# A change to a kernel

A Trainium2 kernel in raw Bass. Each change is traced through the code before it is run; then its result is given, and at the end why.

## The inputs

From the reference program:

~~~python
D_MODEL = 1024
BATCH = 1
SEQ = 512
DEPTH = 1
N_META = 16
BLOCK_Q = 128
A_HEADS = 8
A_HEAD_DIM = 64
A_WIDTH = A_HEADS * A_HEAD_DIM
IDX_HEADS = 8
IDX_DIM = 64
TOPK_MAX = 256
B_HEADS = 8
B_NOPE = 64
B_ROPE = 32
B_V = 64
B_WIDTH = B_HEADS * B_V
Q_LORA = 256
KV_LORA = 128
ROPE_THETA = 10000.0
REL_BUCKETS = 32
REL_MAX_DIST = 128
D_MIX = A_WIDTH + B_WIDTH
IN_SPLITS = (
    A_WIDTH,
    A_WIDTH,
    A_WIDTH,
    A_WIDTH,
    IDX_HEADS * IDX_DIM,
    IDX_DIM,
    IDX_HEADS,
    Q_LORA,
    KV_LORA,
    B_ROPE,
    B_WIDTH,
)
D_IN = sum(IN_SPLITS)
IN_OFFSETS = tuple(int(v) for v in np.cumsum(IN_SPLITS)[:-1])
ALPHA = (2.0 * DEPTH) ** 0.25
BETA = (8.0 * DEPTH) ** -0.25
LN_EPS = 1e-5
RMS_EPS = 1e-6
NEG = float(np.finfo(np.float32).min)
kernel_name = "hymba_dsa_mla_deepnorm"
_drawn_inputs = setup_inputs
def setup_inputs(seed: int = 0) -> dict:
    key = jax.random.key(seed)
    ks = jax.random.split(key, 16)
    f32 = jnp.float32
    nrm = lambda k, shape: jax.random.normal(k, shape, dtype=f32)
    return {
        "x": nrm(ks[0], (BATCH, SEQ, D_MODEL)),
        "meta_tokens": nrm(ks[1], (N_META, D_MODEL)),
        "ln_emb_g": 1.0 + 0.02 * nrm(ks[2], (D_MODEL,)),
        "ln_emb_b": 0.02 * nrm(ks[3], (D_MODEL,)),
        "w_in": nrm(ks[4], (DEPTH, D_MODEL, D_IN)) * D_MODEL ** -0.5,
        "w_uq": nrm(ks[5], (DEPTH, Q_LORA, B_HEADS * (B_NOPE + B_ROPE))) * Q_LORA ** -0.5,
        "q_norm_g": 1.0 + 0.02 * nrm(ks[6], (DEPTH, Q_LORA)),
        "w_ukv": nrm(ks[7], (DEPTH, KV_LORA, B_HEADS * (B_NOPE + B_V))) * KV_LORA ** -0.5,
        "kv_norm_g": 1.0 + 0.02 * nrm(ks[8], (DEPTH, KV_LORA)),
        "rel_bias": 0.2 * nrm(ks[9], (REL_BUCKETS, A_HEADS)),
        "w_out": nrm(ks[10], (DEPTH, D_MIX, D_MODEL)) * (D_MIX ** -0.5) * BETA,
        "ln_post_g": 1.0 + 0.02 * nrm(ks[11], (DEPTH, D_MODEL)),
        "ln_post_b": 0.02 * nrm(ks[12], (DEPTH, D_MODEL)),
    }
def setup_inputs(seed=0):
    import zlib
    import numpy as np
    out = dict(_drawn_inputs(seed))
    spreads = {}
    factors = {'ln_emb_g': 2.732,
     'ln_emb_b': 2.824,
     'q_norm_g': 8.0,
     'kv_norm_g': 8.0,
     'rel_bias': 8.0,
     'ln_post_g': 2.829,
     'ln_post_b': 2.887}
    for name, (base, spread) in spreads.items():
        noise = np.random.default_rng([zlib.crc32(name.encode()), seed]).standard_normal(out[name].shape)
        drawn = base * np.exp(spread * noise) if base else spread * noise
        out[name] = __import__('jax').numpy.asarray(drawn.astype(out[name].dtype))
    for name, factor in factors.items():
        out[name] = (out[name] * factor).astype(out[name].dtype)
    return out
~~~

## The kernel

This version passes the check below. Parts that the changes do not touch are left out, as marked.

~~~python
import math
from contextlib import ExitStack
import concourse.bass as bass
import concourse.mybir as mybir
import numpy as np
F32 = mybir.dt.float32
F32R = mybir.dt.float32r
BF16 = mybir.dt.bfloat16
ALU = mybir.AluOpType
ACT = mybir.ActivationFunctionType
AX_X = mybir.AxisListType.X
P = 128
D = 1024
DC = D // P
META = 16
NQ = 512
T = META + NQ
QT = NQ // P
TILES = [(4, META), (0, P), (1, P), (2, P), (3, P)]
HEADS = 8
HD = 64
PAIRS = HEADS // 2
ROPE = 32
QL = 256
KVL = 128
TOPK = 128
PICKED = TOPK - META
ROUNDS = PICKED // 8
SWAP = [*range(16, 32), *range(16)]
BUCKETS = 32
ALPHA = 2.0 ** 0.25
LN_EPS = 1e-5
RMS_EPS = 1e-6
SCALE_A = HD ** -0.5
SCALE_B = (HD + ROPE) ** -0.5
SCALE_W = HEADS ** -0.5
MASKED = float(2.0 ** 100)
FUTURE = -1e38
TAKEN = -3.4e38
QA, KA, VA, GA, QI, KI, WI, CQ, CKV, KPE, GB = 0, 512, 1024, 1536, 2048, 2560, 2624, 2632, 2888, 3016, 3048
CHUNKS = [(128 * j, min(128, T - 128 * j)) for j in range(5)]
KEYS = [r if j < QT else 2 * r for j, (t0, r) in enumerate(CHUNKS)]
NK = [META + 128 * (i + 1) for i in range(QT)]
POFF = [0, 144, 416, 816]
PW = 1344
SOFF = [800, 0, 1024, 272]
UNITS = [[3, 1, 0], [2]]
CO = [0, 512, 912, 1184, 1328]
IOFF = [896, 1024, 512, 0]
IW = 1280
VECW = 656
RING = 4
RAW = 3
BLOCKS = [("cq", 0), ("cq", 1), ("ckv", 0), ("kk", 0), ("qi", 0), ("qi", 1), ("gate", 0), ("gate", 1), ("qi", 2),
# ... lines 55 to 59 left out
EXTRA = [("out", 4), ("out", 5)]
NB = {b: n for n, b in enumerate(BLOCKS)}
UPQ = [(("uv", 0), 4), (("uqk", 2), 0), (("uqk", 2), 2), (("uqk", 2), 4)]
UPK = [(("uv", 0), 6), (("uv", 0), 7), (("uqk", 2), 6), (("uqk", 2), 7)]
SLOT, PREV = [], []
# ... lines 65 to 74 left out
LOW_BY_DVE = [b in (("out", 0), ("out", 2), ("out", 4)) for b in BLOCKS]
FIRST_BLOCKS = 2
GAIN_BY_DVE = [u % 2 == 1 for u in range(DC)]
def last_reader(b):
    kind, n = BLOCKS[b]
    return {"ckv": ("ckv", 0, 1), "kk": ("kk", 0, 1),
            "uqpe": ("qpe", 1, 0), "uv": ("kn", 1, 1), "uqk": ("kn", 3, 1), "va": ("va", n // 2, 4),
            "ka": ("ka", n, 1), "out": ("out", n, 3)}.get(kind, (kind, n, 0))
def schedule():
    order, loaded = [], [0]
    def need(block, extra=0):
        while loaded[0] < len(BLOCKS) and (loaded[0] <= NB[block] or extra):
            prev = PREV[loaded[0]]
            if (prev is not None and ("J",) + last_reader(prev) not in order
                    or BLOCKS[loaded[0]] in EXTRA and ("S", 2 * HEADS - 1) not in order):
                assert loaded[0] > NB[block], (block, BLOCKS[prev])
                break
            extra -= loaded[0] > NB[block]
            order.append(("W", loaded[0]))
            loaded[0] += 1
    def job(kind, n=0, m=0, extra=1):
        block = {"cq": ("cq", 1), "ckv": ("ckv", 0), "kk": ("kk", 0), "qpe": ("uqpe", 0), "uv": ("uv", 0),
                 "qn": UPQ[n % PAIRS][0], "kn": UPK[n % PAIRS][0], "va": ("va", 2 * n + 1)}.get(kind, (kind, n))
        need(block)
        order.append(("J", kind, n, m))
        need(block, extra)
# ... lines 101 to 120 left out
    def pick(count):
        for _ in range(min(count, len(halves))):
            order.append(("TOPK", *halves.pop(0)))
# ... lines 124 to 223 left out
    for half in range(2):
# ... lines 225 to 241 left out
ORDER = schedule()
JOBS = [s[1:] for s in ORDER if s[0] == "J"]
NJ = {j: n for n, j in enumerate(JOBS)}
LAST_PIECES = [(0, 448), (448, 832), (832, D)]
TAIL = min(n for n, j in enumerate(JOBS) if j[0] == "out" and j[1] >= 4)
FRONT = range(NJ["uv", 0, 0], NJ["va", 0, 0] + 1)
def bank_of(j):
    if j in FRONT:
        n = (0, 2, 3, 1)[(j - FRONT[0]) % 4]
        return n if n >= 2 else (FRONT[0] + n) % 2
    if JOBS[j] == ("ckv", 0, 0):
        return 3
    if j >= TAIL:
        n = (j - TAIL) % 4
        return n if n >= 2 else (TAIL + n) % 2
    return j % 2
BANK = [bank_of(j) for j in range(len(JOBS))]
PRIOR = [max([i for i in range(j) if BANK[i] == BANK[j]], default=None) for j in range(len(JOBS))]
EMPTY = {"cq": (1, 0), "ckv": (1, 0), "kk": (4, 2), "qi": (1, 1), "gate": (1, 0), "qpe": (0, 2), "uv": (1, 0),
         "qn": (1, 1), "kn": (1, 1), "va": (1, 0), "qa": (2, 2), "ka": (4, 4), "out": (0, 1), "tq": (2, 0)}
BY_ACT, BY_DVE = [0], [0]
# ... lines 263 to 265 left out
BLOCK_OF = {"cq": lambda n, m: [("cq", 0), ("cq", 1)], "ckv": lambda n, m: [("ckv", 0)],
# ... lines 267 to 269 left out
MIXED = [s[1] for s in ORDER if s[0] == "MIX"]
LAST_JOB = [NJ[last_reader(_b)] for _b in range(len(BLOCKS))]
LAST_IN_JOB = max(n for n, j in enumerate(JOBS) if j[0] not in ("out", "tq"))
DROP_ROUNDS = (P - PICKED) // 8
TOPK_HALF = [lambda r: (3,), lambda r: (0, 1, 2) if r < DROP_ROUNDS else (1, 2)]
def topk_count(r, half):
    return 2 * sum(len(TOPK_HALF[half](n)) for n in range(r))
def build(nc, x, meta, ln_emb_g, ln_emb_b, rel_bias, ln_post_g, ln_post_b, weights, gains, onehot, cos_t,
          sin_t, out):
    vec_dram = nc.dram_tensor("bias_vector", (HEADS, VECW), F32, kind="Internal").ap()
    bias_dram = nc.dram_tensor("bias_by_distance", (HEADS, P, VECW), F32, kind="Internal").ap()
    ctx = ExitStack()
    with ctx:
        def sb(name, shape, dt=F32, into=None):
            return (into or ctx).enter_context(nc.sbuf_tensor(name, shape, dt))
        def sem(name):
            return ctx.enter_context(nc.semaphore(name))
        res = sb("res", [P, QT, D])
        hh = sb("hh", [P, DC, T], F32R)
        hl = sb("hl", [P, DC, T], F32R)
        raw = sb("raw", [P, RAW, DC, P])
        wh = sb("wh", [P, DC, RING * P], F32R)
# ... lines 292 to 312 left out
        mv = sb("mv", [P, 5, 2])
        rstd = sb("rstd", [P, 5])
        nmr = sb("nmr", [P, 5])
# ... lines 316 to 319 left out
        gain = sb("gain", [P, 2 * DC + 3])
        gcol, bcol = gain[:, 0:DC], gain[:, DC:2 * DC]
        rb = sb("rb", [BUCKETS, HEADS])
# ... lines 323 to 353 left out
        x_meta = pt[0:META, 1, 0:D]
        emb_g, emb_b = pt[:, 0, 0:D], pt[:, 1, 0:D]
        post_g, post_b = pr[:, 0, 0:D], pr[:, 1, 0:D]
        oh_sb = iw[0:BUCKETS, 0:VECW]
        vec_sb = mix[0:HEADS, 0:2, :].rearrange("p a n -> p (a n)")[:, 0:VECW]
        drop_back = bass.AP(drop[:, :].tensor, drop[:, :].offset + P - 1, [drop[:, :].ap[0], [-1, P]])
        ps_s = ctx.enter_context(nc.psum_tensor("ps_s", [P, 1536], F32))
        ps_t = ctx.enter_context(nc.psum_tensor("ps_t", [P, 1024], F32))
        ps_o = ctx.enter_context(nc.psum_tensor("ps_o", [P, 512], F32))
        ps_j = ctx.enter_context(nc.psum_tensor("ps_j", [P, 2, 512], F32))
        x_in = [sem(f"x_in{t}") for t in range(5)]
        par_in = sem("par_in")
        emb_in = sem("emb_in")
        tab_in = sem("tab_in")
        oh_in = sem("oh_in")
        raw_in = [sem(f"raw_in{s}") for s in range(RAW)]
        vec_out = sem("vec_out")
        rep_out = sem("rep_out")
# ... lines 372 to 375 left out
        made = sem("made")
        w_low = sem("w_low")
        w_low_dve = sem("w_low_dve")
        w_high = sem("w_high")
        w_high_dve = sem("w_high_dve")
        w_high_pool = sem("w_high_pool")
        w_first_act = sem("w_first_act")
        xn_dve = sem("xn_dve")
        xn_act = sem("xn_act")
        center = sem("center")
        first_in = [sem(f"first_in{b}") for b in range(FIRST_BLOCKS)]
        scaled = sem("scaled")
        res_done = sem("res_done")
# ... lines 389 to 395 left out
        h_high = sem("h_high")
        h_high_act = sem("h_high_act")
        shift = sem("shift")
        y_pool = sem("y_pool")
        h_low = sem("h_low")
# ... lines 401 to 405 left out
        vec_mm = sem("vec_mm")
# ... lines 407 to 445 left out
        def hbank(c):
            return (ps_s[:, 512:1024], ps_o[:, :], ps_t[:, 512:1024], ps_s[:, 1024:1536])[c % 4]
        def unit(u):
            i, a = u % 4, u // 4
            return (2 * i, 2 * i + 1), slice(META + 256 * a, META + 256 * a + 256)
        def ibank(h, u):
            w = (512, 512, 256)[u]
            if h % 2 == 0:
                return ps_s[:, 512 * u:512 * u + w]
            return ps_o[:, 0:w] if u == 2 else ps_t[:, 512 * u:512 * u + w]
        def job_bank(j):
            if BANK[j] >= 2:
                return ps_t[:, 512 * BANK[j] - 1024:512 * BANK[j] - 512]
            return ps_j[:, BANK[j], :]
        def vec_bank(n):
            return (ps_s[0:HEADS, 0:512], ps_t[0:HEADS, P:P + VECW - 512])[n]
        def mixed(low_, c):
            if c < 4:
                return (hl if low_ else hh)[:, c, 0:NQ]
            return (mbl if low_ else mbh)[:, c - 4, :]
        def cells(buf, b):
            kind = BLOCKS[b][0]
            rows = 4 if kind == "uqpe" else DC
            cols = {"kk": HD + ROPE + HEADS}.get(kind, P)
            return buf[:, 0:rows, 0:cols]
        def raw_of(b):
            return cells(raw[:, b % RAW, :, :], b)
        def ring_of(high, b):
            buf, slot = (wh if high else wl), SLOT[b]
            if slot >= RING:
                buf, slot = (wxh if high else wxl), slot - RING
            return cells(buf[:, :, slot * P:slot * P + P], b)
        def low_made(eng, b):
            eng.wait_ge(w_low, max(LOW_BY_DVE[:b + 1].count(False), FIRST_BLOCKS) + 4 - FIRST_BLOCKS)
            if any(LOW_BY_DVE[:b + 1]):
                eng.wait_ge(w_low_dve, LOW_BY_DVE[:b + 1].count(True))
        def slot_free(eng, b):
            if PREV[b] is not None:
                eng.wait_ge(job_mm, LAST_JOB[PREV[b]] + 1)
            if SLOT[b] >= RING:
                eng.wait_ge(s_min, 8 * HEADS)
        def high_made(eng, b):
            if b == FIRST_BLOCKS:
                eng.wait_ge(w_high_pool, 3)
            else:
                eng.wait_ge(w_high, b - FIRST_BLOCKS)
        def low_part(eng, b, done):
            high_made(eng, b)
            slot_free(eng, b)
            eng.tensor_tensor(ring_of(False, b), raw_of(b), ring_of(True, b).bitcast(F32),
                              ALU.subtract).then_inc(done, 1)
        def high_part(act, b):
            act.wait_ge(raw_in[b % RAW], 16 * (b // RAW + 1))
            slot_free(act, b)
            act.activation(ring_of(True, b), raw_of(b), ACT.Copy).then_inc(w_high, 1)
        def q_free(act, kind, n):
            if kind == "qi" and n >= 2:
                act.wait_ge(i_mm, 3 * (n - 1))
            if kind == "qa":
                act.wait_ge(i_mm, 3 * PAIRS)
                if n >= 2:
                    act.wait_ge(s_mm, 2 * (HEADS + 2 * n - 2))
        def k_free(act, n):
            if n:
                act.wait_ge(s_mm, 2 * (HEADS + 2 * n))
            else:
                act.wait_ge(s_mm, 2 * HEADS)
                act.wait_ge(job_mm, NJ["kn", PAIRS - 1, 1] + 1)
                act.wait_ge(rope_t, 2)
                act.wait_ge(low_dve, 3)
                act.wait_ge(kp, 5)
                act.wait_ge(qpe_in, 32 * PAIRS)
        block = ctx.enter_context(nc.Block())
        @block.sync
        def _(sp):
            sp.dma_start(x_meta, meta).then_inc(x_in[4], 16)
            def tile_in(t):
                sp.dma_start(res[:, t, :], x[0, t * P:(t + 1) * P, :]).then_inc(x_in[t], 16)
            tile_in(0)
            tile_in(1)
            sp.dma_start(gain[:, :], gains).then_inc(par_in, 16)
            sp.dma_start(rb[:, :], rel_bias).then_inc(par_in, 16)
            sp.dma_start(oh_sb, onehot).then_inc(oh_in, 16)
            tile_in(2)
            for half in range(2):
                c = slice(4 * half, 4 * half + 4)
                for b in range(FIRST_BLOCKS):
                    sp.dma_start(raw[:, b, c, :], weights[b, :, c, :]).then_inc(raw_in[b] if half else first_in[b], 16)
                if half == 0:
                    tile_in(3)
            for b in range(FIRST_BLOCKS, len(BLOCKS)):
                if b >= RAW:
                    low_made(sp, b - RAW)
                sp.dma_start(raw_of(b), cells(weights[b], b)).then_inc(raw_in[b % RAW], 16)
                if b == 5:
                    sp.dma_start(cos_sb[:, :], cos_t).then_inc(tab_in, 16)
                    sp.dma_start(sin_sb[:, :], sin_t).then_inc(tab_in, 16)
                if b == 3:
                    sp.wait_ge(x_t, 1)
                    sp.dma_start(emb_g, ln_emb_g.partition_broadcast(P)).then_inc(emb_in, 16)
                    sp.dma_start(emb_b, ln_emb_b.partition_broadcast(P)).then_inc(emb_in, 16)
            sp.wait_ge(job_mm, NJ["tq", 2 * HEADS - 1, 0] + 1)
            sp.dma_start(post_g, ln_post_g[0].partition_broadcast(P)).then_inc(post_in, 16)
            sp.dma_start(post_b, ln_post_b[0].partition_broadcast(P)).then_inc(post_in, 16)
            for t in range(QT - 1):
                sp.wait_ge(y_pool, t + 1)
                sp.dma_start(out[0, t * P:(t + 1) * P, :], res[:, t, :]).then_inc(y_out, 16)
            for n in (0, 2):
                a, b = LAST_PIECES[n]
                sp.wait_ge(y_done, n + 1)
                sp.dma_start(out[0, NQ - P:NQ, a:b], res[:, QT - 1, a:b]).then_inc(y_out, 16)
            sp.wait_ge(y_out, 16 * (QT + 2))
        @block.gpsimd
        def _(pool):
# ... lines 560 to 577 left out
                                   pattern=[[-1, 144]], channel_multiplier=1).then_inc(made, 1)
            def first_low(n):
                c = slice(2 * n, 2 * n + 2)
                pool.tensor_tensor(wl[:, c, 0:2 * P].rearrange("p c (b n) -> p b c n", b=2), raw[:, 0:2, c, :],
                                   wh[:, c, 0:2 * P].rearrange("p c (b n) -> p b c n", b=2).bitcast(F32),
                                   ALU.subtract).then_inc(w_low, 1)
            pool.wait_ge(w_first_act, 1)
            pool.wait_ge(w_high_dve, 1)
            first_low(0)
            first_low(1)
            for b in range(FIRST_BLOCKS):
                pool.wait_ge(raw_in[b], 16)
                pool.tensor_copy(wh[:, 4:8, b * P:b * P + P], raw[:, b, 4:8, :]).then_inc(w_high_pool, 1)
            pool.wait_ge(w_high_pool, 2)
            first_low(2)
            first_low(3)
            pool.wait_ge(raw_in[2], 16)
            pool.tensor_copy(ring_of(True, 2), raw_of(2)).then_inc(w_high_pool, 1)
            for stage, *arg in ORDER:
                if stage == "W":
                    if arg[0] > 1 and not LOW_BY_DVE[arg[0]]:
                        low_part(pool, arg[0], w_low)
                elif stage == "RES":
# ... lines 601 to 603 left out
                    if arg[0] % 2 == 0:
                        pool.tensor_tensor(res[:, t, :], res[:, t, :], emb_g, ALU.mult).then_inc(res_done, 1)
                    else:
                        pool.wait_ge(res_done, 2 * t + 1)
                        pool.tensor_tensor(res[:, t, :], res[:, t, :], emb_b, ALU.add).then_inc(res_done, 1)
                elif stage == "KPE":
                    k0, k1 = k_b[HD:HD + ROPE, 0, :], k_b[HD:HD + ROPE, 1, :]
# ... lines 611 to 613 left out
                    pool.wait_ge(tab_in, 32)
                    pool.tensor_tensor(k1, k1, cos_sb[HD:HD + ROPE, :], ALU.mult).then_inc(kp, 1)
                    pool.tensor_tensor(k0, k0, sin_sb[HD:HD + ROPE, :], ALU.mult).then_inc(kp, 1)
                    pool.wait_ge(kp, 3)
                    pool.tensor_tensor(k0, k0, k1, ALU.add).then_inc(kp, 1)
# ... lines 619 to 626 left out
                elif stage == "R":
                    g = arg[0]
                    k = g % 2
                    for n, i in enumerate(UNITS[0] + UNITS[1]):
                        a = pr[:, k, POFF[i]:POFF[i] + NK[i]]
                        if n in (0, 3):
                            pool.wait_ge(r_done, 2 * g + (1 if n == 0 else 2))
                        pool.tensor_scalar(a, a, rden[:, k, n:n + 1], 1.0, ALU.mult, ALU.mult).then_inc(scaled, 1)
                    pool.wait_ge(scaled, 4 * g + 4)
                    if g == 0:
# ... lines 637 to 660 left out
        def _(act):
            def spread_bias(h):
                src = bass.AP(bias_dram.tensor, h * P * VECW, [[VECW - 1, P], [1, T]])
                if h >= 4:
                    act.wait_ge(folded, QT * (h - 3))
                act.dma_start(bias[:, h % 4, :], src).then_inc(bias_in[h], 16)
            def deviation(n):
                t, r = TILES[n]
                act.wait_ge(stats, n + 1)
                act.activation(rstd[0:r, t:t + 1], mv[0:r, t, 1:2], ACT.Sqrt, bias=eps_ln[0:r, 0:1]).then_inc(root, 1)
            def negative(n):
                t = TILES[n][0]
                act.activation(nmr[:, t:t + 1], mv[:, t, 0:1], ACT.Copy, scale=-1.0).then_inc(center, 1)
            def normal(n, need):
                t, r = TILES[n]
                src = x_meta if t == 4 else res[:, t, :]
                act.wait_ge(shift, need)
                if n > 2:
                    act.wait_ge(center, 2 * n - 5)
                    act.activation(nmr[:, t:t + 1], nmr[:, t:t + 1], ACT.Copy, scale=rstd[:, t:t + 1]).then_inc(center, 1)
                    act.wait_ge(center, 2 * n - 4)
                act.activation(src, src, ACT.Identity, bias=nmr[0:r, t:t + 1],
                               scale=rstd[0:r, t:t + 1]).then_inc(xn_act, 1)
            def gains_of(u):
                act.wait_ge(x_t, u + 2)
                for n, c in enumerate(unit(u)[0]):
                    half = hbank(u)[:, 256 * n:256 * n + 256]
                    act.activation(half, half, ACT.Identity, bias=bcol[:, c:c + 1],
                                   scale=gcol[:, c:c + 1]).then_inc(h_aff_act, 1)
            def high(u):
                chunks, s = unit(u)
                if GAIN_BY_DVE[u]:
                    act.wait_ge(h_aff, 2 * GAIN_BY_DVE[:u + 1].count(True))
                else:
                    act.wait_ge(h_aff_act, 2 * GAIN_BY_DVE[:u + 1].count(False))
                act.activation(hh[:, chunks[0]:chunks[1] + 1, s], hbank(u).rearrange("p (c n) -> p c n", c=2),
                               ACT.Copy).then_inc(h_high, 1)
            deviation(0)
            normal(0, 2)
            deviation(1)
            normal(1, 4)
            deviation(2)
            act.wait_ge(first_in[0], 16)
            act.activation(wh[:, 0:4, 0:P], raw[:, 0, 0:4, :], ACT.Copy).then_inc(w_first_act, 1)
            act.wait_ge(par_in, 32)
            gains_of(0)
            high(0)
            deviation(3)
            negative(3)
            high(1)
            gains_of(2)
            high(2)
            normal(3, 6)
            deviation(4)
            negative(4)
            high(3)
            normal(4, 7)
            gains_of(4)
            high(4)
            high(5)
            gains_of(6)
            high(6)
            high(7)
            for stage, *arg in ORDER:
# ... lines 725 to 727 left out
                elif stage == "J":
# ... lines 729 to 733 left out
                    if kind == "cq":
                        act.activation(cq_t[:, n, :], bank, ACT.Copy).then_inc(job_act, 1)
                        act.wait_ge(job_act, BY_ACT[j + 1])
                        act.activation(cqh[:, n, :], cq_t[:, n, :], ACT.Square).then_inc(sq_high, 1)
                    elif kind == "ckv":
                        s = slice(264 * m, 264 * m + 264)
                        act.activation(ckv_t[:, s], bank[:, 0:264], ACT.Copy).then_inc(job_act, 1)
                        act.wait_ge(job_act, BY_ACT[j + 1])
                        act.activation(ckh[:, s], ckv_t[:, s], ACT.Square).then_inc(sq_high, 1)
                    elif kind == "kk":
                        for v in range(2):
                            act.activation(ki[HD * v:HD * v + HD, 0, 264 * m:264 * m + 264], bank[0:HD, 0:264],
                                           ACT.Copy).then_inc(job_act, 1)
                        act.activation(k_b[HD:HD + ROPE, 1, 264 * m:264 * m + 264], bank[HD:HD + ROPE, 0:264],
                                       ACT.Copy).then_inc(job_act, 1)
                        a, b = (META, 0) if m == 0 else (0, 264 - META)
                        act.activation(wit[:, b:b + 264 - a], bank[HD + ROPE:HD + ROPE + HEADS, a:264],
                                       ACT.Copy).then_inc(job_act, 1)
                    elif kind == "qi":
                        q_free(act, kind, n)
                        act.activation(qs[:, n % 2, 0, :], bank, ACT.Copy, scale=SCALE_A).then_inc(job_act, 1)
                    elif kind == "qa":
                        q_free(act, kind, n)
# ... lines 757 to 863 left out
                elif stage == "TP":
# ... lines 865 to 867 left out
                    if g >= 2:
                        act.wait_ge(o_mm, g // 2)
                    act.activation(pt[:, k, 0:512], ps_t[:, 0:512], ACT.Copy).then_inc(t_act, 1)
                elif stage == "MIX":
                    c = arg[0]
# ... lines 873 to 875 left out
                    else:
                        act.wait_ge(o_mm, PAIRS)
                    act.activation(mixed(False, c), mix[:, c, :], ACT.Copy).then_inc(mix_h, 1)
                elif stage == "LNB":
                    t = arg[0]
                    act.wait_ge(stats, 5 + t + 1)
                    act.activation(rstd[:, t:t + 1], mv[:, t, 1:2], ACT.Sqrt, bias=eps_ln[:, 0:1]).then_inc(root, 1)
                    if t == QT - 1:
                        a, b = LAST_PIECES[1]
                        act.wait_ge(y_done, 2)
                        act.dma_start(out[0, NQ - P:NQ, a:b], res[:, t, a:b]).then_inc(y_out, 16)
                    if t < QT - 1:
                        act.wait_ge(centred, 2 * t + 2)
                        act.wait_ge(shift, 7 + t + 1)
                        y = res[:, t, :]
                        act.activation(y, y, ACT.Identity, scale=rstd[:, t:t + 1]).then_inc(xn_done, 1)
        @block.vector
        def _(dve):
            dve.memset(eps_ln[:, :], LN_EPS).then_inc(eps, 1)
            dve.memset(eps_rms[:, :], RMS_EPS).then_inc(eps, 1)
            dve.wait_ge(eps, 2)
            def stat(n, half):
                t, r = TILES[n]
                src = x_meta if t == 4 else res[:, t, :]
                if half == 0:
                    dve.wait_ge(x_in[t], 16)
                dve.bn_stats(st[0:r, t, half, :], src[0:r, 512 * half:512 * half + 512]).then_inc(bn_s, 1)
                if half == 1:
                    dve.wait_ge(bn_s, 2 * n + 2)
                    dve.bn_aggr(mv[0:r, t, :], st[0:r, t, :, :].rearrange("p a b -> p (a b)")).then_inc(stats, 1)
            def inverse(n, done):
                t, r = TILES[n]
                dve.wait_ge(root, n + 1)
                dve.reciprocal(rstd[0:r, t:t + 1], rstd[0:r, t:t + 1]).then_inc(shift, 1)
                dve.wait_ge(shift, done)
                if n < 2:
                    dve.scalar_tensor_tensor(out=nmr[0:r, t:t + 1], in0=mv[0:r, t, 0:1], scalar=-1.0,
                                             in1=rstd[0:r, t:t + 1], op0=ALU.mult, op1=ALU.mult).then_inc(shift, 1)
                elif n == 2:
                    for x in (0, 512):
                        part = res[:, t, x:x + 512]
                        dve.tensor_scalar(part, part, mv[:, t, 0:1], rstd[:, t:t + 1], ALU.subtract,
                                          ALU.mult).then_inc(xn_dve, 1)
            def gains_of(u):
                dve.wait_ge(x_t, u + 2)
                for n, c in enumerate(unit(u)[0]):
                    half = hbank(u)[:, 256 * n:256 * n + 256]
                    dve.tensor_scalar(half, half, gcol[:, c:c + 1], bcol[:, c:c + 1], ALU.mult,
                                      ALU.add).then_inc(h_aff, 1)
            def low(u):
                chunks, s = unit(u)
                dve.wait_ge(h_high, u + 1)
                c = slice(chunks[0], chunks[1] + 1)
                dve.tensor_tensor(hl[:, c, s], hbank(u).rearrange("p (c n) -> p c n", c=2), hh[:, c, s].bitcast(F32),
                                  ALU.subtract).then_inc(h_low, 1)
            stat(0, 0)
            stat(0, 1)
            stat(1, 0)
            inverse(0, 1)
            stat(1, 1)
            stat(2, 0)
            inverse(1, 3)
            stat(2, 1)
            stat(3, 0)
            inverse(2, 5)
            stat(3, 1)
            dve.wait_ge(first_in[1], 16)
            dve.tensor_copy(wh[:, 0:4, P:2 * P], raw[:, 1, 0:4, :]).then_inc(w_high_dve, 1)
            dve.wait_ge(par_in, 32)
            gains_of(1)
            stat(4, 0)
            inverse(3, 6)
            stat(4, 1)
            low(0)
            gains_of(3)
            low(1)
            inverse(4, 7)
            low(2)
            low(3)
            pm = ps_t[:, 0:P].rearrange("p (c n) -> p c n", c=DC)
            dve.wait_ge(x_t, 1)
            dve.tensor_tensor(pm, pm, gcol[:, :].unsqueeze(2).broadcast_to((P, DC, META)), ALU.mult).then_inc(meta_s, 1)
            dve.wait_ge(meta_s, 1)
            dve.tensor_tensor(pm, pm, bcol[:, :].unsqueeze(2).broadcast_to((P, DC, META)), ALU.add).then_inc(meta_s, 1)
            dve.wait_ge(meta_s, 2)
# ... lines 961 to 972 left out
            for stage, *arg in ORDER:
# ... lines 974 to 976 left out
                elif stage == "J":
# ... lines 978 to 982 left out
                    if kind == "cq":
                        dve.wait_ge(job_act, BY_ACT[j + 1])
                        dve.tensor_tensor(cq_sq[:, n, :], cq_t[:, n, :], cq_t[:, n, :], ALU.mult).then_inc(squared, 1)
                        dve.wait_ge(squared, 2 * n + 1)
                        dve.wait_ge(sq_high, n + 1)
# ... lines 988 to 1182 left out
                elif stage == "LNA":
                    t = arg[0]
                    dve.wait_ge(job_dve, BY_DVE[NJ["out", 5, t] + 1])
                    if t < QT - 1:
                        dve.bn_stats(st[:, t, 0, :], res[:, t, 0:512]).then_inc(bn_s, 1)
                    else:
                        for n in range(2):
                            dve.bn_stats(st4[:, n, :], res[:, t, 256 * n:256 * n + 256]).then_inc(bn_s, 1)
                elif stage == "LNQ":
                    dve.wait_ge(job_dve, BY_DVE[NJ["out", 6, QT - 1] + 1])
                    dve.bn_stats(st4[:, 2, :], res[:, QT - 1, 512:768]).then_inc(bn_s, 1)
                elif stage == "LNB" and arg[0] < QT - 1:
                    t = arg[0]
                    dve.wait_ge(job_dve, BY_DVE[NJ["out", 7, t] + 1])
                    dve.bn_stats(st[:, t, 1, :], res[:, t, 512:1024]).then_inc(bn_s, 1)
                    dve.wait_ge(bn_s, 10 + 2 * t + 2)
                    dve.bn_aggr(mv[:, t, :], st[:, t, :, :].rearrange("p a b -> p (a b)")).then_inc(stats, 1)
                    dve.wait_ge(post_in, 32)
                    dve.wait_ge(stats, 5 + t + 1)
                    for n in range(2):
                        y = res[:, t, 512 * n:512 * n + 512]
                        dve.scalar_tensor_tensor(out=y, in0=y, scalar=mv[:, t, 0:1], in1=post_g[:, 512 * n:512 * n + 512],
                                                 op0=ALU.subtract, op1=ALU.mult).then_inc(centred, 1)
                    dve.wait_ge(root, 8 + t + 1)
                    dve.reciprocal(rstd[:, t:t + 1], rstd[:, t:t + 1]).then_inc(shift, 1)
                elif stage == "LNB":
                    t = QT - 1
                    dve.wait_ge(job_dve, BY_DVE[NJ["out", 7, t] + 1])
                    dve.bn_stats(st4[:, 3, :], res[:, t, 768:1024]).then_inc(bn_s, 1)
                    dve.wait_ge(bn_s, 10 + 2 * t + 4)
                    dve.bn_aggr(mv[:, t, :], st4[:, :, :].rearrange("p a b -> p (a b)")).then_inc(stats, 1)
                    dve.wait_ge(post_in, 32)
                    dve.wait_ge(stats, 5 + QT)
                    for n in range(2):
                        y = res[:, t, 512 * n:512 * n + 512]
                        dve.scalar_tensor_tensor(out=y, in0=y, scalar=mv[:, t, 0:1], in1=post_g[:, 512 * n:512 * n + 512],
                                                 op0=ALU.subtract, op1=ALU.mult).then_inc(ln_s, 1)
                    dve.wait_ge(root, 8 + t + 1)
                    dve.reciprocal(rstd[:, t:t + 1], rstd[:, t:t + 1]).then_inc(shift, 1)
                    dve.wait_ge(shift, 7 + QT)
                    dve.wait_ge(ln_s, 2)
                    for a, b in LAST_PIECES:
                        y = res[:, t, a:b]
                        dve.scalar_tensor_tensor(out=y, in0=y, scalar=rstd[:, t:t + 1], in1=post_b[:, a:b],
                                                 op0=ALU.mult, op1=ALU.add).then_inc(y_done, 1)
        @block.tensor
        def _(pe):
            def busy(count):
                for _ in range(count):
                    pe.transpose(ps_j[:, 1, 0:P], ident[:, :], ident[:, :])
            pe.wait_ge(made, 2)
            busy(30)
            pe.wait_ge(xn_act, 1)
            for c in range(DC):
                last = pe.transpose(ps_t[:, c * META:(c + 1) * META], x_meta[:, c * P:(c + 1) * P],
                                    ident[0:META, 0:META])
            last.then_inc(x_t, 1)
            pe.wait_ge(oh_in, 16)
            pe.wait_ge(par_in, 32)
            for n, (a, b) in enumerate([(0, 512), (512, VECW)]):
                pe.matmul(vec_bank(n), rb[:, :], oh_sb[:, a:b], start=True, stop=True).then_inc(vec_mm, 1)
            def spread(u):
                chunks, s = unit(u)
                if u >= 4:
                    pe.wait_ge(h_low, u - 3)
                for n, c in enumerate(chunks):
                    for k in range(2):
                        a = 256 * n + P * k
                        last = pe.transpose(hbank(u)[:, a:a + P], res[:, 2 * (u // 4) + k, c * P:(c + 1) * P], ident[:, :])
                last.then_inc(x_t, 1)
            def high(u, between=None):
                chunks, s = unit(u)
                a = 256 * (u // 4)
                if u % 4 < 2:
                    pe.wait_ge(w_first_act, 1)
                    pe.wait_ge(w_high_dve, 1)
                else:
                    pe.wait_ge(w_high_pool, 2)
                pe.wait_ge(h_high, u + 1)
                for c in chunks:
                    for k in range(2):
                        pe.matmul(ps_j[:, k, a:a + 256], wh[:, c, k * P:k * P + P], hh[:, c, s], start=c == 0, stop=False,
                                  skip_group_check=True)
                if between is not None:
                    low(between)
                pe.wait_ge(w_low, u % 4 + 1)
                for c in chunks:
                    for k in range(2):
                        pe.matmul(ps_j[:, k, a:a + 256], wl[:, c, k * P:k * P + P], hh[:, c, s], start=False, stop=False,
                                  skip_group_check=True)
            def low(u):
                chunks, s = unit(u)
                a = 256 * (u // 4)
                pe.wait_ge(h_low, u + 1)
                for k in range(2):
                    for c in chunks:
                        last = pe.matmul(ps_j[:, k, a:a + 256], wh[:, c, k * P:k * P + P], hl[:, c, s], start=False,
                                         stop=c == DC - 1, skip_group_check=True)
                    if u == DC - 1:
                        last.then_inc(job_mm, 1)
            busy(6)
            pe.wait_ge(xn_act, 2)
            pe.wait_ge(xn_dve, 1)
            spread(0)
            spread(1)
            pe.wait_ge(xn_dve, 2)
            spread(2)
            spread(3)
            high(0)
            high(1)
            low(0)
            high(2, 1)
            high(3)
            pe.wait_ge(xn_act, 4)
            spread(4)
            spread(5)
            low(2)
            spread(6)
            low(3)
            spread(7)
            high(4)
            low(4)
            high(5)
            low(5)
            high(6)
# ... lines 1308 to 1310 left out
            pe.wait_ge(meta_s, 4)
            def passes(dst, weights, states, rows, flip=False, ready=None, part=(True, True)):
                (wa, wb), (ha, hb) = weights, states
                n, count = 0, 3 * len(rows)
                for r in rows:
                    if ready:
                        ready(r)
                    for w, h in ((wa, ha), (wa, hb), (wb, ha)):
                        a, b = (h(r), w(r)) if flip else (w(r), h(r))
                        last = pe.matmul(dst, a, b, start=n == 0 and part[0], stop=n == count - 1 and part[1])
                        n += 1
                return last
            def both(high, low_, f):
                return (lambda r: f(high, r)), (lambda r: f(low_, r))
            def output_part(n, m, start, end):
                high, low_, s = wh, wl, SLOT[NB["out", n]] * P
                if s >= RING * P:
                    high, low_, s = wxh, wxl, s - RING * P
                base = 4 if n < 4 else 0
                def ready(i):
                    pe.wait_ge(mix_h, MIXED.index(base + i) + 1)
                    pe.wait_ge(mix_l, MIXED.index(base + i) + 1 + int(base == 0 and i >= 2))
                dst = job_bank(NJ["out", n, m])[:, 0:256].rearrange("p (a n) -> p a n", a=2)
                return passes(dst, both(high, low_, lambda x, i: x[:, 2 * i:2 * i + 2, s:s + P]),
                              both(False, True, lambda x, i: mixed(x, base + i)[:, m * P:m * P + P]), range(start, end),
                              flip=True, ready=ready if n in (0, 4, 5) and m == 0 else None, part=(start == 0, end == 4))
            def bank_free(j):
                if j < FRONT[0] and BANK[j] >= 2:
                    pe.wait_ge(h_low, DC)
                elif BANK[j] >= 2 and (PRIOR[j] is None or PRIOR[j] < FRONT[0]):
                    pe.wait_ge(i_add, 4 * HEADS)
                elif BANK[j] >= 2 and j >= TAIL > PRIOR[j]:
                    pe.wait_ge(t_act, 2 * HEADS)
                    pe.wait_ge(t_dve, 2 * HEADS)
                elif PRIOR[j] is not None:
                    pe.wait_ge(job_act, BY_ACT[PRIOR[j] + 1])
                    if BY_DVE[PRIOR[j] + 1]:
                        pe.wait_ge(job_dve, BY_DVE[PRIOR[j] + 1])
# ... lines 1349 to 1557 left out
        elif kind in ("uqpe", "uv", "uqk"):
# ... lines 1559 to 1576 left out
def tables():
    half = BUCKETS // 2
    k = np.arange(VECW)
    dist = np.maximum(np.where(k <= T, NK[-1] - P - k, NK[-1] - P + VECW - k), 0)
    far = half + (np.log(np.maximum(dist, 1).astype(np.float32) / np.float32(half))
                  / np.float32(math.log(128 / half)) * np.float32(BUCKETS - half)).astype(np.int32)
    bucket = np.where(dist < half, dist, np.minimum(far, BUCKETS - 1))
    onehot = (np.arange(BUCKETS)[:, None] == bucket[None, :]).astype(np.float32)
    freq = np.float32(10000.0) ** (-np.arange(0, ROPE, 2, dtype=np.float32) / np.float32(ROPE))
    ang = np.arange(T, dtype=np.float32)[None, :] * freq.astype(np.float32)[:, None]
    cos, sin = np.cos(ang), np.sin(ang)
    return onehot, np.tile(np.concatenate([cos, cos]), (4, 1)), np.tile(np.concatenate([-sin, sin]), (4, 1))
NAMES = ["x", "meta_tokens", "ln_emb_g", "ln_emb_b", "rel_bias", "ln_post_g", "ln_post_b"]
def kernel(**inputs):
# ... lines 1591 to 1600 left out
    args = [nc.dram_tensor(n, a.shape, mybir.dt.from_np(a.dtype), kind="ExternalInput").ap()
            for n, a in arrays.items()]
    out = nc.dram_tensor("out", (1, NQ, D), F32, kind="ExternalOutput").ap()
# ... lines 1604 to 1607 left out
~~~

## The check

Each version is built for the chip and then run in the instruction-level simulator with its race detector on. The run must end, and the outputs must be finite and agree with the reference within bounds. A version can fail by a data race, a semaphore race, a deadlock, NaN or inf, wrong values, a read of memory that it has not written, or a refusal by the build. The simulator fills memory that was never written with NaN and refuses most reads of bytes that still belong to an earlier tile. The race detector takes semaphore waits and drains, with what follows from them, as order. Queue order serves between TensorE's matmuls and transposes, except in the row-tile case below; on another engine it does not order a compute instruction's write after an earlier compute instruction's read, whatever the distance. It also counts as data races, when nothing orders them, two engines on one PSUM bank and 32-partition quadrant, reads included; two matmuls from different row tiles of one tiling mode into one bank and quadrant; and two Pool instructions in which different Q7 cores both read or both write the same 16 partitions, the cores being counted from each operand's start partition. A wait on an engine's compute instruction covers its earlier compute instructions. Most reads of SBUF or PSUM bytes last written under another tensor's name are refused, padding included.

## Change 1, to the kernel above

~~~diff
--- before.py
+++ after.py
@@ -362,6 +362,7 @@
         ps_o = ctx.enter_context(nc.psum_tensor("ps_o", [P, 512], F32))
         ps_j = ctx.enter_context(nc.psum_tensor("ps_j", [P, 2, 512], F32))
         x_in = [sem(f"x_in{t}") for t in range(5)]
+        x_right = [sem(f"x_right{t}") for t in range(2)]
         par_in = sem("par_in")
         emb_in = sem("emb_in")
         tab_in = sem("tab_in")
@@ -379,7 +380,6 @@
         w_high = sem("w_high")
         w_high_dve = sem("w_high_dve")
         w_high_pool = sem("w_high_pool")
-        w_first_act = sem("w_first_act")
         xn_dve = sem("xn_dve")
         xn_act = sem("xn_act")
         center = sem("center")
@@ -486,7 +486,7 @@
                 eng.wait_ge(s_min, 8 * HEADS)
         def high_made(eng, b):
             if b == FIRST_BLOCKS:
-                eng.wait_ge(w_high_pool, 3)
+                eng.wait_ge(w_high_pool, 4)
             else:
                 eng.wait_ge(w_high, b - FIRST_BLOCKS)
         def low_part(eng, b, done):
@@ -518,20 +518,17 @@
         block = ctx.enter_context(nc.Block())
         @block.sync
         def _(sp):
-            sp.dma_start(x_meta, meta).then_inc(x_in[4], 16)
             def tile_in(t):
                 sp.dma_start(res[:, t, :], x[0, t * P:(t + 1) * P, :]).then_inc(x_in[t], 16)
-            tile_in(0)
-            tile_in(1)
-            sp.dma_start(gain[:, :], gains).then_inc(par_in, 16)
-            sp.dma_start(rb[:, :], rel_bias).then_inc(par_in, 16)
-            sp.dma_start(oh_sb, onehot).then_inc(oh_in, 16)
-            tile_in(2)
+            for t in range(2):
+                sp.dma_start(res[:, t, 0:512], x[0, t * P:(t + 1) * P, 0:512]).then_inc(x_in[t], 16)
+                sp.dma_start(res[:, t, 512:1024], x[0, t * P:(t + 1) * P, 512:1024]).then_inc(x_right[t], 16)
             for half in range(2):
                 c = slice(4 * half, 4 * half + 4)
                 for b in range(FIRST_BLOCKS):
                     sp.dma_start(raw[:, b, c, :], weights[b, :, c, :]).then_inc(raw_in[b] if half else first_in[b], 16)
                 if half == 0:
+                    tile_in(2)
                     tile_in(3)
             for b in range(FIRST_BLOCKS, len(BLOCKS)):
                 if b >= RAW:
@@ -581,14 +578,17 @@
                 pool.tensor_tensor(wl[:, c, 0:2 * P].rearrange("p c (b n) -> p b c n", b=2), raw[:, 0:2, c, :],
                                    wh[:, c, 0:2 * P].rearrange("p c (b n) -> p b c n", b=2).bitcast(F32),
                                    ALU.subtract).then_inc(w_low, 1)
-            pool.wait_ge(w_first_act, 1)
+            pool.wait_ge(xn_dve, 2)
+            pool.wait_ge(first_in[0], 16)
+            pool.tensor_copy(wh[:, 0:4, 0:P], raw[:, 0, 0:4, :]).then_inc(w_high_pool, 1)
+            pool.wait_ge(w_high_pool, 1)
             pool.wait_ge(w_high_dve, 1)
             first_low(0)
             first_low(1)
             for b in range(FIRST_BLOCKS):
                 pool.wait_ge(raw_in[b], 16)
                 pool.tensor_copy(wh[:, 4:8, b * P:b * P + P], raw[:, b, 4:8, :]).then_inc(w_high_pool, 1)
-            pool.wait_ge(w_high_pool, 2)
+            pool.wait_ge(w_high_pool, 3)
             first_low(2)
             first_low(3)
             pool.wait_ge(raw_in[2], 16)
@@ -669,16 +669,17 @@
                 act.wait_ge(stats, n + 1)
                 act.activation(rstd[0:r, t:t + 1], mv[0:r, t, 1:2], ACT.Sqrt, bias=eps_ln[0:r, 0:1]).then_inc(root, 1)
             def negative(n):
-                t = TILES[n][0]
-                act.activation(nmr[:, t:t + 1], mv[:, t, 0:1], ACT.Copy, scale=-1.0).then_inc(center, 1)
-            def normal(n, need):
                 t, r = TILES[n]
-                src = x_meta if t == 4 else res[:, t, :]
-                act.wait_ge(shift, need)
-                if n > 2:
-                    act.wait_ge(center, 2 * n - 5)
-                    act.activation(nmr[:, t:t + 1], nmr[:, t:t + 1], ACT.Copy, scale=rstd[:, t:t + 1]).then_inc(center, 1)
-                    act.wait_ge(center, 2 * n - 4)
+                act.activation(nmr[0:r, t:t + 1], mv[0:r, t, 0:1], ACT.Copy, scale=-1.0).then_inc(center, 1)
+            def scaled_mean(n, done):
+                t, r = TILES[n]
+                act.wait_ge(shift, n + 1)
+                act.wait_ge(center, done - 1)
+                act.activation(nmr[0:r, t:t + 1], nmr[0:r, t:t + 1], ACT.Copy, scale=rstd[0:r, t:t + 1]).then_inc(center, 1)
+            def normal(n, half, done):
+                t, r = TILES[n]
+                src = (x_meta if t == 4 else res[:, t, :])[:, 512 * half:512 * half + 512]
+                act.wait_ge(center, done)
                 act.activation(src, src, ACT.Identity, bias=nmr[0:r, t:t + 1],
                                scale=rstd[0:r, t:t + 1]).then_inc(xn_act, 1)
             def gains_of(u):
@@ -695,26 +696,38 @@
                     act.wait_ge(h_aff_act, 2 * GAIN_BY_DVE[:u + 1].count(False))
                 act.activation(hh[:, chunks[0]:chunks[1] + 1, s], hbank(u).rearrange("p (c n) -> p c n", c=2),
                                ACT.Copy).then_inc(h_high, 1)
+            act.dma_start(x_meta, meta).then_inc(x_in[4], 16)
+            act.dma_start(gain[:, :], gains).then_inc(par_in, 16)
+            act.dma_start(rb[:, :], rel_bias).then_inc(par_in, 16)
+            act.dma_start(oh_sb, onehot).then_inc(oh_in, 16)
             deviation(0)
-            normal(0, 2)
+            negative(0)
+            scaled_mean(0, 2)
+            normal(0, 0, 2)
             deviation(1)
-            normal(1, 4)
+            negative(1)
+            normal(0, 1, 2)
+            scaled_mean(1, 4)
             deviation(2)
-            act.wait_ge(first_in[0], 16)
-            act.activation(wh[:, 0:4, 0:P], raw[:, 0, 0:4, :], ACT.Copy).then_inc(w_first_act, 1)
+            normal(1, 0, 4)
+            normal(1, 1, 4)
             act.wait_ge(par_in, 32)
             gains_of(0)
             high(0)
+            high(1)
+            gains_of(2)
             deviation(3)
             negative(3)
-            high(1)
-            gains_of(2)
             high(2)
-            normal(3, 6)
+            scaled_mean(3, 6)
+            normal(3, 0, 6)
+            normal(3, 1, 6)
+            high(3)
             deviation(4)
             negative(4)
-            high(3)
-            normal(4, 7)
+            scaled_mean(4, 8)
+            normal(4, 0, 8)
+            normal(4, 1, 8)
             gains_of(4)
             high(4)
             high(5)
@@ -886,7 +899,7 @@
                         act.dma_start(out[0, NQ - P:NQ, a:b], res[:, t, a:b]).then_inc(y_out, 16)
                     if t < QT - 1:
                         act.wait_ge(centred, 2 * t + 2)
-                        act.wait_ge(shift, 7 + t + 1)
+                        act.wait_ge(shift, 5 + t + 1)
                         y = res[:, t, :]
                         act.activation(y, y, ACT.Identity, scale=rstd[:, t:t + 1]).then_inc(xn_done, 1)
         @block.vector
@@ -899,19 +912,18 @@
                 src = x_meta if t == 4 else res[:, t, :]
                 if half == 0:
                     dve.wait_ge(x_in[t], 16)
+                elif t < 2:
+                    dve.wait_ge(x_right[t], 16)
                 dve.bn_stats(st[0:r, t, half, :], src[0:r, 512 * half:512 * half + 512]).then_inc(bn_s, 1)
                 if half == 1:
                     dve.wait_ge(bn_s, 2 * n + 2)
                     dve.bn_aggr(mv[0:r, t, :], st[0:r, t, :, :].rearrange("p a b -> p (a b)")).then_inc(stats, 1)
-            def inverse(n, done):
+            def inverse(n):
                 t, r = TILES[n]
                 dve.wait_ge(root, n + 1)
                 dve.reciprocal(rstd[0:r, t:t + 1], rstd[0:r, t:t + 1]).then_inc(shift, 1)
-                dve.wait_ge(shift, done)
-                if n < 2:
-                    dve.scalar_tensor_tensor(out=nmr[0:r, t:t + 1], in0=mv[0:r, t, 0:1], scalar=-1.0,
-                                             in1=rstd[0:r, t:t + 1], op0=ALU.mult, op1=ALU.mult).then_inc(shift, 1)
-                elif n == 2:
+                if n == 2:
+                    dve.wait_ge(shift, 3)
                     for x in (0, 512):
                         part = res[:, t, x:x + 512]
                         dve.tensor_scalar(part, part, mv[:, t, 0:1], rstd[:, t:t + 1], ALU.subtract,
@@ -931,25 +943,26 @@
             stat(0, 0)
             stat(0, 1)
             stat(1, 0)
-            inverse(0, 1)
+            inverse(0)
             stat(1, 1)
             stat(2, 0)
-            inverse(1, 3)
+            inverse(1)
             stat(2, 1)
-            stat(3, 0)
-            inverse(2, 5)
-            stat(3, 1)
+            inverse(2)
             dve.wait_ge(first_in[1], 16)
             dve.tensor_copy(wh[:, 0:4, P:2 * P], raw[:, 1, 0:4, :]).then_inc(w_high_dve, 1)
             dve.wait_ge(par_in, 32)
             gains_of(1)
-            stat(4, 0)
-            inverse(3, 6)
-            stat(4, 1)
+            stat(3, 0)
+            stat(3, 1)
             low(0)
             gains_of(3)
+            inverse(3)
             low(1)
-            inverse(4, 7)
+            stat(4, 0)
+            stat(4, 1)
+            low(2)
+            inverse(4)
             low(2)
             low(3)
             pm = ps_t[:, 0:P].rearrange("p (c n) -> p c n", c=DC)
@@ -1219,7 +1232,7 @@
                                                  op0=ALU.subtract, op1=ALU.mult).then_inc(ln_s, 1)
                     dve.wait_ge(root, 8 + t + 1)
                     dve.reciprocal(rstd[:, t:t + 1], rstd[:, t:t + 1]).then_inc(shift, 1)
-                    dve.wait_ge(shift, 7 + QT)
+                    dve.wait_ge(shift, 5 + QT)
                     dve.wait_ge(ln_s, 2)
                     for a, b in LAST_PIECES:
                         y = res[:, t, a:b]
@@ -1231,16 +1244,18 @@
                 for _ in range(count):
                     pe.transpose(ps_j[:, 1, 0:P], ident[:, :], ident[:, :])
             pe.wait_ge(made, 2)
-            busy(30)
-            pe.wait_ge(xn_act, 1)
+            busy(17)
+            pe.wait_ge(oh_in, 16)
+            pe.wait_ge(par_in, 32)
+            for n, (a, b) in enumerate([(0, 512), (512, VECW)]):
+                pe.matmul(vec_bank(n), rb[:, :], oh_sb[:, a:b], start=True, stop=True).then_inc(vec_mm, 1)
+            busy(3)
+            pe.wait_ge(xn_act, 2)
             for c in range(DC):
                 last = pe.transpose(ps_t[:, c * META:(c + 1) * META], x_meta[:, c * P:(c + 1) * P],
                                     ident[0:META, 0:META])
             last.then_inc(x_t, 1)
-            pe.wait_ge(oh_in, 16)
-            pe.wait_ge(par_in, 32)
-            for n, (a, b) in enumerate([(0, 512), (512, VECW)]):
-                pe.matmul(vec_bank(n), rb[:, :], oh_sb[:, a:b], start=True, stop=True).then_inc(vec_mm, 1)
+            busy(4)
             def spread(u):
                 chunks, s = unit(u)
                 if u >= 4:
@@ -1253,11 +1268,8 @@
             def high(u, between=None):
                 chunks, s = unit(u)
                 a = 256 * (u // 4)
-                if u % 4 < 2:
-                    pe.wait_ge(w_first_act, 1)
-                    pe.wait_ge(w_high_dve, 1)
-                else:
-                    pe.wait_ge(w_high_pool, 2)
+                pe.wait_ge(w_high_dve, 1)
+                pe.wait_ge(w_high_pool, 1 if u % 4 < 2 else 3)
                 pe.wait_ge(h_high, u + 1)
                 for c in chunks:
                     for k in range(2):
@@ -1280,11 +1292,11 @@
                                          stop=c == DC - 1, skip_group_check=True)
                     if u == DC - 1:
                         last.then_inc(job_mm, 1)
-            busy(6)
-            pe.wait_ge(xn_act, 2)
+            pe.wait_ge(xn_act, 3)
             pe.wait_ge(xn_dve, 1)
             spread(0)
             spread(1)
+            pe.wait_ge(xn_act, 4)
             pe.wait_ge(xn_dve, 2)
             spread(2)
             spread(3)
@@ -1293,12 +1305,13 @@
             low(0)
             high(2, 1)
             high(3)
-            pe.wait_ge(xn_act, 4)
+            low(2)
+            pe.wait_ge(xn_act, 7)
             spread(4)
             spread(5)
-            low(2)
+            low(3)
+            pe.wait_ge(xn_act, 8)
             spread(6)
-            low(3)
             spread(7)
             high(4)
             low(4)
~~~

### Trace

1. The hunks, in the diff's order.
   - New semaphores `x_right[0..1]`; `w_first_act` is removed.
   - `high_made` for block 2 moves from `w_high_pool` 3 to 4.
   - SP: tiles 0 and 1 are loaded as halves, tile 2 later; meta, gain, rb and one-hot loads move to ACT.
   - Pool: the copy of `raw[:,0,0:4]` into `wh`, after `xn_dve` 2; counts move by one.
   - ACT: `negative`, `scaled_mean`, `normal` by halves; new calls and order; LNB `shift` base 5.
   - DVE: `x_right` wait in `stat`; `inverse` loses the shift products; stats, `inverse` and `low` calls reordered; `shift` wait 5 + QT.
   - PE: busy counts, vec matmuls before meta transposes, new `xn_act` waits, `low(2)` and `low(3)` moved.

2. Is every loaded byte waited for? `stat(0,0)` waits `x_in[4]` at 16, with x_meta whole in one DMA. `stat(1,0)` waits `x_in[0]` and reads columns 0:512; `stat(1,1)` has t=0, so it waits `x_right[0]` and reads 512:1024. Tile 1 does the same with `x_right[1]`. Tiles 2 and 3 come whole on `x_in[t]`, waited for in half 0. gain and rb bring `par_in` to 32, the value awaited. This closes.

3. Weight counts: Pool's first copy makes `w_high_pool` 1, the loop makes 2 and 3, and block 2's copy makes 4. PE `high(0)` and `high(1)` wait for 1 plus `w_high_dve` 1; `high(2)` and `high(3)` wait for 3. Pool's `first_low(0)` waits for 1 and for DVE's copy, and `first_low(2)` waits for 3. `tensor_copy` from SBUF to SBUF is legal on Pool. Each value meets its wait.

4. `center` and `shift`: center is 1 after negative(0), 2 scaled(0), 3 negative(1), 4 scaled(1), 5 and 6 for n=3, 7 and 8 for n=4. `scaled_mean(n, done)` waits done-1 = 1, 3, 5, 7. `normal` waits 2, 4, 6, 8. `shift` is one per `inverse`, in order 0 to 4, so `shift >= n+1` names the right reciprocal. LNB then starts at 5, and t=0 waits 6 = 5+t+1; the last waits 5+QT = 9. `negative` reads mv after `deviation`'s stats wait. These agree.

5. `xn_act`: n=0 gives 1, 2; n=1 (tile 0) gives 3, 4; n=3 (tile 2) gives 5, 6; n=4 (tile 3) gives 7, 8. Meta transposes wait 2. `spread(0)`/`spread(1)` use chunks 0 to 3 and wait 3 and `xn_dve` 1; `spread(2)`/`spread(3)` wait 4 and `xn_dve` 2; `spread(4)`/`spread(5)` wait 7; `spread(6)`/`spread(7)` wait 8. All columns are covered.

6. The vec matmuls now precede the meta transposes in the first ps_t bank. Does the vec reader meet a PE write? The reader is on lines left out. The printed DVE code waits `x_t` 1 before pm, and whatever follows it there is ordered behind the transposes. No printed line shows a conflict.

7. Can the front end deadlock? DVE `gains_of(1)` needs `x_t` 3 (spread(1)), which needs `xn_act` 3 and `xn_dve` 1, both made by work ahead of it. `inverse(3)` needs root 4, from ACT after `gains_of(2)` (`x_t` 4). ACT `high(3)` needs `h_aff` 4, from DVE `gains_of(3)`, ahead of `inverse(3)`. DVE `inverse(4)` needs root 5, which ACT makes after `high(3)` and `scaled_mean(3)` (`shift` 4). PE `low(2)` precedes the `xn_act` 7 wait and needs `h_low` 3, which depends on `h_high` 3. No cycle appears.

8. DVE's `low` sequence, hunk joined to context: `low(0)`, `gains_of(3)`, `inverse(3)`, `low(1)`, `stat(4, 0)`, `stat(4, 1)`, `low(2)`, `inverse(4)`, `low(2)`, `low(3)`. The added `low(2)` leaves the context's `low(2)` in place, so it runs twice. Is the repeat harmless? Each writes `hl[:, 4:6, 16:272]` from hbank(2) = `ps_t[:, 512:1024]` and increments `h_low`. Values become 1, 2, 3, 4 (the second low(2)), and 5 for low(3).

9. The PE reader: `low(2)` has `pe.wait_ge(h_low, u + 1)`, which is 3, then matmuls reading `hl[:, c, s]` for c = 4, 5. Value 3 comes from the first DVE `low(2)`. The second DVE `low(2)` rewrites those bytes. Its own wait is `h_high` 3, and the only wait ahead of it is root 5 in `inverse(4)`. ACT's root 5 follows `high(3)`, which waits `h_aff`, and earlier `x_t` values of at most 4. None of these follows PE's `low(2)`, so the write and the read are unordered.

10. PE `low(3)` waits `h_low` 4, now met by the repeat. It reads `hl[:, 6:8, 16:272]` while DVE `low(3)`, the fifth increment, may not have written them. That is a second unordered pair, possibly a read of unwritten bytes.

11. PE `spread(6)` waits `h_low` 6-3 = 3 plus `xn_act` 8, then writes hbank(6) = `ps_t[:, 512:1024]`. DVE's second `low(2)` reads that bank. `xn_act` 8 depends on `shift` 5, from `inverse(4)`, which comes before the repeat and so does not order it. The Trainium skill's PSUM page says two engines on one bank and quadrant at once collide, without arbitration. `spread(7)` waits 4 and writes hbank(3) while `low(3)` may still read it. Later `h_low` waits are one early too.

12. Could the repeated increment be a semaphore race instead? `h_low` has only DVE increments in queue order, and every wait is a threshold, so the value is well defined; the fault lies in the memory it guards. Reaching 9 rather than 8 makes nothing wait for ever.

13. Ranking: the rewrite of hl chunks 4 and 5 against PE `low(2)` lacks an order on any schedule, and likewise `low(3)` and the bank `ps_t[:, 512:1024]`. Unwritten reads or wrong values would only follow from those races on some timings. The forecast is that the race detector reports a data race around the doubled `low(2)`.

Verdict before the run: it fails with a data race (chance of passing: 3 in 100).

### Result

The version failed with a data race.

~~~text
RaceCondition: Single-core race (core 0)
WRITE(hl) without proper synchronization with prior op WRITE(hl) which is DVE instruction #31, but this WRITE is only synchronized with DVE instructions through #30.
Prior Instruction I-1408 : DVE TensorTensor wait:S[h_high]>=3 out=[dt.float32r@hl_set+2128:[[4224, 128], [528, 2], [1, 256]]] in=[dt.float32@ps_t_set+512:[[1024, 128], [1, 512]], dt.float32@hh_set+2128:[[4224, 128], [528, 2], [1, 256]]] op=AluOpType.subtract  update:S[h_low]++1
Current Instruction I-1412 : DVE TensorTensor wait:S[h_high]>=3 out=[dt.float32r@hl_set+2128:[[4224, 128], [528, 2], [1, 256]]] in=[dt.float32@ps_t_set+512:[[1024, 128], [1, 512]], dt.float32@hh_set+2128:[[4224, 128], [528, 2], [1, 256]]] op=AluOpType.subtract  update:S[h_low]++1
~~~

## Trying a fix

Step 8 found the doubled `low(2)`. The message pairs its two writes: offset 2128 = 4*528 + 16 is `hl` chunk 4; I-1408, DVE #31, is the first, I-1412 the repeat, ordered only through #30. One call must go; dropping the second keeps `low(2)` before `inverse(4)`.

~~~diff
--- before.py
+++ after.py
@@ -964,5 +964,4 @@
             low(2)
             inverse(4)
-            low(2)
             low(3)
             pm = ps_t[:, 0:P].rearrange("p (c n) -> p c n", c=DC)
~~~

With one `low(2)`, `h_low` 3 and 4 again name chunks 4 to 5 and 6 to 7, so PE's `low(2)`, `low(3)`, `spread(6)` and `spread(7)` wait for the right writes and bank reads. `inverse(4)` still gets root 5, since ACT's `high(3)` needs only `h_aff` 4, already made. The remaining risk is the left-out reader of the vec matmuls, which now share a bank with later meta transposes. Chance of passing: 84 in 100.

The patched version passed the check.

The run confirms the patch: the repeat is gone and the check passes, though the patched version was not run on a chip. It cures the fault for the check and restores the count behind PE's `low(3)`. It keeps every line that the change added, and no printed line shows another doubled call. The forecast's risk about the vec matmuls' reader rested on left-out lines.

## Why change 1 failed

The deciding rule comes from the check: waits and drains order a write behind an earlier write, and DVE's queue order alone does not. Before the change the printed code called `low(2)` once, so no repeat rewrote its bytes, and `h_low` 3 named that call. The wait inside `inverse(4)` reaches back only to the increment of `stat(4, 1)`, which precedes the first `low(2)`.

On a chip. This kernel was not run on a chip.

The trace in hindsight. The forecast was right; step 8 decided it by joining the hunk to its context. The reported pair, the two DVE writes of `hl`, was not named: step 9 set the rewrite against PE's `low(2)` read instead, also unordered by the printed waits, though the run stopped before showing it. Step 11 is wrong to leave `spread(6)` unordered against the repeat: `xn_act` 8 indeed does not order the two, but `spread(6)` also follows PE's `low(3)`, whose `h_low` 4 is the repeat's own increment, so the repeat's bank read is ordered. Step 13 states the false conclusion with "and the bank `ps_t[:, 512:1024]`". The `spread(7)` doubt holds: `low(3)` is the fifth increment, and the patched version makes it the fourth. Step 6 rested on left-out lines; the patched version settles it for the check only.

To carry over, for the check. When a diff reorders calls in one engine's stream, write out the joined list of added and kept lines and count each call. A duplicated producer both rewrites its bytes and lets every later wait on its semaphore pass one increment early.
